# A change to a kernel

A Trainium2 kernel in raw Bass. Each change is traced through the code before it is run; then its result is given, and at the end why.

## The inputs

From the reference program:

~~~python
D_MODEL = 2048
BATCH = 1
SEQ = 256
DEPTH = 2
N_A_LAYERS = DEPTH // 2
N_B_LAYERS = DEPTH - N_A_LAYERS
Q_BLOCK = 128
ROPE_THETA = 10000.0
NORM_EPS = 1e-6
MLA_HEADS = 12
MLA_NOPE_DIM = 128
MLA_ROPE_DIM = 64
MLA_V_DIM = 128
Q_LORA_RANK = 512
KV_LORA_RANK = 512
DIFF_HEADS = 6
DIFF_HEAD_DIM = 128
DIFF_V_DIM = 2 * DIFF_HEAD_DIM
MEM_TOKENS = 256
MEM_HEADS = 4
MEM_HEAD_DIM = 128
D_FF = 5632
CONV_WIDTH = 3
A_IN_WIDTH = Q_LORA_RANK + KV_LORA_RANK + MLA_ROPE_DIM + MEM_HEADS * MEM_HEAD_DIM
B_IN_WIDTH = DIFF_HEADS * 2 * DIFF_HEAD_DIM + MEM_HEADS * MEM_HEAD_DIM
A_OUT_WIDTH = MLA_HEADS * MLA_V_DIM + MEM_HEADS * MEM_HEAD_DIM
B_OUT_WIDTH = DIFF_HEADS * DIFF_V_DIM + MEM_HEADS * MEM_HEAD_DIM
SHARED_KV_WIDTH = DIFF_HEADS * (2 * DIFF_HEAD_DIM + DIFF_V_DIM)
kernel_name = 'hybrid_mla_diffattn_yoco_convffn'
~~~

The reference program's inputs, by name, type and shape:

~~~text
x: float32 [1, 256, 2048]
mem: float32 [1, 256, 2048]
positions: int32 [1, 256]
a_attn_norm_pre: float32 [1, 2048]
a_w_in: float32 [1, 2048, 1600]
a_q_norm: float32 [1, 512]
a_w_uq: float32 [1, 512, 2304]
a_kv_norm: float32 [1, 512]
a_w_ukv: float32 [1, 512, 3072]
a_mem_norm: float32 [1, 2048]
a_w_mem_kv: float32 [1, 2048, 1024]
a_w_o: float32 [1, 2048, 2048]
a_attn_norm_post: float32 [1, 2048]
shared_kv_norm: float32 [2048]
shared_w_kv: float32 [2048, 3072]
b_attn_norm_pre: float32 [1, 2048]
b_w_in: float32 [1, 2048, 2048]
b_lambda_q1: float32 [1, 128]
b_lambda_k1: float32 [1, 128]
b_lambda_q2: float32 [1, 128]
b_lambda_k2: float32 [1, 128]
b_subln: float32 [1, 256]
b_mem_norm: float32 [1, 2048]
b_w_mem_kv: float32 [1, 2048, 1024]
b_w_o: float32 [1, 2048, 2048]
b_attn_norm_post: float32 [1, 2048]
ffn_norm_pre: float32 [2, 2048]
ffn_w_in: float32 [2, 2048, 11264]
ffn_conv_w: float32 [2, 3, 11264]
ffn_conv_b: float32 [2, 11264]
ffn_w_out: float32 [2, 5632, 2048]
ffn_norm_post: float32 [2, 2048]
~~~

## The kernel

This version passes the check below. Parts that the changes do not touch are left out, as marked.

~~~python
import math
from contextlib import ExitStack
import numpy as np
import concourse.bass as bass
from concourse import mybir
P = 128
F32 = mybir.dt.float32
F32R = mybir.dt.float32r
BF16 = mybir.dt.bfloat16
I32 = mybir.dt.int32
ALU = mybir.AluOpType
ACT = mybir.ActivationFunctionType
AX = mybir.AxisListType.X
S = 256
M = 256
TT = S // P
D = 2048
KC = D // P
# ... lines 19 to 60 left out
FFN_PIECES = ((0, 0, 1024), (0, 1024, 1536), (1, 0, 256), (1, 256, 512), (1, 512, 1024),
              (0, 1536, 2048), (1, 1024, 2048))
SKV_PIECES = ((0, 0, 1024), (1, 0, 512), (1, 512, 1024), (0, 1024, 2048), (1, 1024, 2048))
PIECES_IN0, PIECES_SKV = 0, len(FFN_PIECES)
PIECES_IN1 = PIECES_SKV + len(SKV_PIECES)
PIECES_OUT = PIECES_IN1 + len(FFN_PIECES)
# ... lines 67 to 97 left out
def program(nc, x_in, mem_in, positions, inv_freq, w, vec, out):
    with ExitStack() as ctx:
        sem = lambda name: ctx.enter_context(nc.semaphore(name))
# ... lines 101 to 105 left out
        x = at("x", [P, TT, D], F32, X0)
# ... lines 107 to 111 left out
        y_f = at("y_f", [P, TT, D], F32, XT0)
        gain_f = at("gain_f", [P, D], F32, XT0 + 16 * KB)
# ... lines 114 to 117 left out
        mem = at("mem", [P, 2, D], F32, H0 + 64 * KB)
# ... lines 119 to 149 left out
        gain_ob = at("gain_ob", [P, D], F32, H0)
        probs = at("probs", [P, 2, 2, 512], F32, H0 + 12 * KB)
        pT = at("pT", [P, 2, 512], F32, H0 + 20 * KB)
        y_o = at("y_o", [P, TT, D], F32, H0 + 24 * KB)
        gain_o = at("gain_o", [P, D], F32, H0 + 80 * KB)
# ... lines 155 to 163 left out
        ident = at("ident", [P, P], F32, m + 512)
        diag = at("diag", [P, TT, P], F32, m + 1024)
        rstd_row = at("rstd_row", [P, S], F32, m + 1024)
# ... lines 167 to 176 left out
        rstd = at("rstd", [P, TT], F32, m + 4544)
# ... lines 178 to 182 left out
        ones = at("ones", [P, P], F32, m + 4704)
# ... lines 184 to 197 left out
        ps = ctx.enter_context(nc.psum_tensor("ps", [P, 8, 512], F32))
# ... lines 199 to 216 left out
        consts_ready = sem("consts_ready")
        pool_step = sem("pool_step")
        tr_ready = sem("tr_ready")
        tr_copied = sem("tr_copied")
        tr_hi = sem("tr_hi")
        tr_lo = sem("tr_lo")
        sq_ready = sem("sq_ready")
# ... lines 224 to 226 left out
        diag_ready = sem("diag_ready")
# ... lines 228 to 342 left out
        def _(pool):
            nc.gpsimd.memset(eps[:, :], EPS).then_inc(eps_ready, 1)
            nc.gpsimd.memset(ident[:, :], 0.0).then_inc(pool_step, 1)
# ... lines 346 to 348 left out
            for t, ready in ((ident, ident_ready), (ident_b, consts_ready)):
# ... lines 350 to 355 left out
            nc.gpsimd.memset(ones[:, :], 1.0).then_inc(consts_ready, 1)
# ... lines 357 to 367 left out
        def _(pe):
# ... lines 369 to 372 left out
            def product(s0, steps, tile_no, xhi, xlo, parts, width=512, chunks=2, per=0, i=None,
# ... lines 374 to 381 left out
                for k, parts_now in turns:
# ... lines 383 to 390 left out
                    for c in range(chunks):
# ... lines 392 to 396 left out
                        for mode, bank, o0, on, tok, cols in parts_now:
                            rows = RD if bank >= 4 else P
                            dst = ps[0:rows, bank if bank >= 4 else pair + bank, o0:o0 + on]
                            first = n_ch == 0 and bank not in seen
                            seen.add(bank)
# ... lines 402 to 465 left out
                         (lambda a, k=k: a[:, k * P:(k + 1) * P])) for k in range(4)]
            def kv_parts():
                ks = [("T", 0, 256 * h, 256, every,
                       (lambda a, h=h: a[:, 256 * h:256 * h + P])) for h in range(2)]
                pick = lambda a: a.rearrange("p (h n) -> p h n", h=2)[:, :, P:2 * P]
                return ks + [("N", 1, 256 * t, 256, tok_t[t], pick) for t in range(TT)]
            def uq_parts():
                return [("T", k // 2, 256 * (k % 2), 256, every,
                         (lambda a, k=k: a[:, k * P:(k + 1) * P])) for k in range(3)]
            done = {"C": 0, "N": 0}
            items_done = [0]
            def phase_free():
                if done["N"]:
                    pe.wait_ge(tr_lo, done["N"])
                if done["C"]:
                    pe.wait_ge(tr_copied, done["C"])
                if items_done[0]:
                    pe.wait_ge(o_lo, items_done[0])
            def norm_group(src, g, diag=diag, tiles=range(TT)):
                for c in range(2):
                    for t in tiles:
                        f0 = (2 * g + c) * P
                        mm = nc.tensor.matmul(ps[:, 4 + g % 4, 256 * c + P * t:256 * c + P * t + P],
                                              src[:, t, f0:f0 + P], diag[:, t, :],
                                              start=True, stop=True, skip_group_check=True)
                if TT - 1 in tiles:
                    mm.then_inc(tr_ready, 1)
            def norm_transpose(src, chunks, diag_no, diag=diag):
                phase_free()
                pe.wait_ge(diag_ready, diag_no)
                for g in range(chunks // 2):
                    if g >= 4:
                        pe.wait_ge(tr_lo, done["N"] + g - 3)
                    norm_group(src, g, diag)
                done["N"] += chunks // 2
            def plain_transpose(src, g, tiles):
                for c in range(2):
                    for t in tiles:
                        f0, o0 = (2 * g + c) * P, 256 * c + P * t
                        mm = nc.tensor.transpose(ps[:, 4 + g % 4, o0:o0 + P], src[:, t, f0:f0 + P],
                                                 ident[:, :])
# ... lines 507 to 516 stand in the diff
                pe.wait_ge(rope_ready, rope_no)
                for k, src in enumerate(blocks):
                    mm = nc.tensor.transpose(ps[:, bank, P * k:P * (k + 1)], src, ident[:, :])
                mm.then_inc(tr_ready, 1)
                done["C"] += 1
            rot = scratch[:, 0].rearrange("p a b -> p (a b)")
            def unrotated_transpose(bank, buffer, rows, raw_no):
                pe.wait_ge(raw_ready, raw_no)
                for t in range(TT):
                    mm = nc.tensor.transpose(ps[:, bank, P * t:P * t + rows],
                                             pe_raw[0:rows, buffer, P * t:P * (t + 1)],
                                             ident[0:rows, 0:rows])
                mm.then_inc(unrotated, 1)
            def attend_a():
                items, n = ITEMS_A, len(ITEMS_A)
                phase_free()
                pe.wait_ge(pair_act, OA_T)
                pe.wait_ge(pair_dve, OA_T)
                def scores(t):
                    kind, h = items[t]
                    if t >= 4:
                        pe.wait_ge(e_ready, t - 3)
                    b = t % 4
                    for q in range(TT):
                        if kind == "mem":
                            mm = nc.tensor.matmul(ps[:, b, 256 * q:256 * q + M],
                                                  qmT_a[:, h, q * P:(q + 1) * P], kmT_a[:, h, :],
                                                  start=q == 0, stop=True, skip_group_check=True)
                            continue
                        nk = (q + 1) * P
                        dst = ps[:, b, P * q:P * q + nk]
                        nc.tensor.matmul(dst, qnT[:, h, q * P:(q + 1) * P], kT_a[:, h, 0:nk],
                                         start=q == 0, stop=False, skip_group_check=True)
                        nc.tensor.matmul(dst, qpT[:, h // 2, q * P:(q + 1) * P],
                                         kpT[:, h % 2, 0:nk], start=False, stop=False,
                                         skip_group_check=True)
                        mm = causal(b, q)
                    mm.then_inc(s_ready, 1)
                def transposes(t):
                    kind, h = items[t]
                    pe.wait_ge(p_ready, t + 1)
                    if t >= 2:
# ... lines 559 to 585 left out
            def causal(bank, q):
                return nc.tensor.matmul(ps[:, bank, P * 2 * q:P * 2 * q + P], ident_b[:, :],
                                        mask_b[:, :], start=False, stop=True,
                                        skip_group_check=True)
            def probs_transpose(kind, src, bank):
# ... lines 591 to 594 left out
                for a, b in moves:
                    mm = nc.tensor.transpose(ps[:, bank, b:b + P], src[:, a:a + P], ident[:, :])
# ... lines 597 to 634 left out
                probs_transpose("diff" if t < BH else "mem", probs_b(t)[:, 0, :], PT_BANK_B)
            def outputs_b(t):
                pe.wait_ge(pT_copied, T0_B + t + 1)
                pe.wait_ge(o_lo, T0_B + t)
                p, dst = pT_b(t), ps[:, OUT_BANK_B, :]
                if t < BH:
                    nc.tensor.matmul(dst[:, 0:VD], p[:, 0:P], v_b[:, 0, t, :], start=True,
                                     stop=True, skip_group_check=True)
                    nc.tensor.matmul(dst[:, VD:2 * VD], p[:, P:2 * P], v_b[:, 0, t, :],
                                     start=False, stop=False, skip_group_check=True)
                    mm = nc.tensor.matmul(dst[:, VD:2 * VD], p[:, 2 * P:3 * P], v_b[:, 1, t, :],
                                          start=False, stop=True, skip_group_check=True)
                else:
                    mm = mem_output(dst, vm_b, t - BH, p)
                mm.then_inc(o_ready, 1)
            def sub_transpose(h, base_n):
                pe.wait_ge(on_scaled, h + 1)
                if h >= 2:
                    pe.wait_ge(tr_lo, base_n + h - 1)
                for c in range(2):
                    for t in range(TT):
                        o0 = 256 * c + P * t
                        mm = nc.tensor.transpose(ps[:, FREE_B[h % 2], o0:o0 + P],
                                                 o_nat[:, h, t, P * c:P * (c + 1)], ident[:, :])
                mm.then_inc(tr_ready, 1)
            def keep_busy(n):
                for _ in range(n):
                    nc.tensor.matmul(ps[:, WARM_BANK, 0:P], ident_b[:, :], ident_b[:, :], start=True,
                                     stop=True, skip_group_check=True)
            pe.wait_ge(consts_ready, 1)
            keep_busy(14)
            pe.wait_ge(gains_landed, 16)
            pe.wait_ge(ident_ready, 1)
            nc.tensor.transpose(ps[:, 3, 0:N_GAIN], gain_rows[0:N_GAIN, :],
                                ident[0:N_GAIN, 0:N_GAIN]).then_inc(tr_ready, 1)
            def mem_group(g):
                pe.wait_ge(mem_landed[MEM_PIECE_OF[g]], 16)
                if g >= 4:
                    pe.wait_ge(tr_lo, g - 3)
                plain_transpose(mem, g, range(TT)).then_inc(tr_ready, 1)
            def after_first(k):
                if k + MEM_AHEAD < DSTEPS:
# ... lines 677 to 683 stand in the diff
                    pe.wait_ge(tr_lo, DSTEPS)
                    for layer in range(2):
                        for j in range(4):
                            mm = nc.tensor.transpose(ps[:, 5 + layer, 88 * j:88 * (j + 1)],
                                                     conv_rows[:, layer, j, :],
                                                     ident[0:2 * FC, 0:2 * FC])
                        mm.then_inc(tr_ready, 1)
            keep_busy(10)
            mem_group(0)
            keep_busy(24)
            product(MEMA, DSTEPS, MEMA_T, mT_hi, mT_lo, kv_parts(),
                    late=[(k, None, tr_lo, k + 1) for k in range(DSTEPS)], after=after_first,
                    between=lambda k: k == 0 and mem_group(1))
            product(MEMA + DSTEPS, DSTEPS, MEMA_T + 1, mT_hi, mT_lo, kv_parts(),
                    after=conv_transposes)
            done["N"], done["C"] = DSTEPS, 4
            product(MEMB, DSTEPS, MEMB_T, mT_hi, mT_lo, kv_parts())
            phase_free()
            for t in range(TT):
                pe.wait_ge(x_landed[t], 16)
            base_n = done["N"]
            def x_group(g):
                if g >= 4:
                    pe.wait_ge(tr_lo, base_n + g - 3)
                x_transpose(g, range(TT)).then_inc(tr_ready, 1)
            product(MEMB + DSTEPS, DSTEPS, MEMB_T + 1, mT_hi, mT_lo, kv_parts(), after=x_group)
            done["N"] += DSTEPS
            product(QLAT, DSTEPS, QLAT_T, xT_hi, xT_lo, n_parts(),
                    late=[(k, None, tr_lo, base_n + k + 1) for k in range(DSTEPS)])
            kpe_parts = [("T", 7, 0, 256, every, (lambda a: a[:, LORA:KVW]))]
            product(KVLAT, KC, KVLAT_T, xT_hi, xT_lo, n_parts() + kpe_parts, width=KVW, chunks=1)
            norm_transpose(lat[:, 0], 4, 2)
            product(QMEM, DSTEPS, QMEM_T, xT_hi, xT_lo, t_parts(),
                    after=lambda k: k == 1 and unrotated_transpose(6, 0, RD, 1))
            norm_transpose(lat[:, 1], 4, 3, diag_kv)
            rope_transpose(6, [rot[:, P * t:P * (t + 1)] for t in range(TT)], 1)
            qpe_blocks = [rot[:, P * t:P * (t + 1)] for t in range(TT)]
            for j in range(6):
                product(UQ + j * LSTEPS, LSTEPS, UQ_T + j, latq_hi, latq_lo, uq_parts(), width=384,
                        after=lambda k: k == 0 and j > 0 and
                        unrotated_transpose(7, (j - 1) % 2, P, 1 + j))
# ... lines 725 to 740 left out
                    for j in range(2):
                        product(s0 + j * steps, steps, t0 + j, xhi, xlo, n_parts(),
                                per=2 * steps, i=i, per_t=2, late=late if j == 0 else (),
                                first_chunk=first_chunk, hold=HOLD if j == 1 else 0)
            h_count = [0]
            def ffn_in(s_in, t_in, pieces, diag_no):
                phase_free()
                pe.wait_ge(x_piece, pieces + 1)
                base_n = done["N"]
                done["N"] += DSTEPS + 1
                done["C"] += 1
                def first_group(t):
                    for c in range(2):
                        mm = nc.tensor.transpose(ps[:, 4 + t, P * c:P * (c + 1)],
                                                 x[:, t, P * c:P * (c + 1)], ident[:, :])
                    mm.then_inc(tr_ready, 1)
                def group(g, tiles):
                    for c in range(2):
                        for t in tiles:
                            f0, o0 = (2 * g + c) * P, 256 * c + P * t
                            mm = nc.tensor.transpose(ps[:, FFN_BANK[g], o0:o0 + P],
                                                     x[:, t, f0:f0 + P], ident[:, :])
                    return mm
                first_group(0)
                group(1, [0])
                group(2, [0])
                pe.wait_ge(x_piece, pieces + 3)
                first_group(1)
                tiles = lambda j, **kw: merged_product(s_in + j * DSTEPS, t_in + j, 4 * (j % 2), **kw)
                def second_group(k):
                    if k == 0:
                        pe.wait_ge(x_piece, pieces + 4)
                        group(1, [1]).then_inc(tr_ready, 1)
                def between(k):
                    if k == 0:
                        pe.wait_ge(x_piece, pieces + 5)
                        group(2, [1]).then_inc(tr_ready, 1)
                        pe.wait_ge(tr_lo, base_n + 1)
                        group(3, range(TT)).then_inc(tr_ready, 1)
                    if k == 2:
                        pe.wait_ge(x_piece, pieces + len(FFN_PIECES))
                    if 2 <= k < 6:
# ... lines 783 to 789 stand in the diff
                      late=[(k, tr_lo, base_n + k + 2) for k in range(DSTEPS)], after=between,
                      halfway=second_group)
                pe.wait_ge(tr_copied, done["C"])
                with pe.Fori(0, FJ - 1) as i:
                    for j in (1, 2):
                        tiles(j, per=2 * DSTEPS, i=i, per_t=2)
                tiles(2 * FJ - 1)
                h_count[0] += FJ
                pe.wait_ge(h_lo, h_count[0] - 1)
            pe.wait_ge(o_lo, items_done[0] - 2)
            wide_product(OA, OA_T, DSTEPS, xT_hi, xT_lo, [(DSTEPS - 1, None, o_lo, items_done[0])])
            ffn_in(IN0, IN0_T, PIECES_IN0, 4)
            def skv_transposes(k, part):
                if part == 1 and k == FSTEPS - 2:
                    phase_free()
                    pe.wait_ge(x_piece, PIECES_SKV + 1)
                    for g in range(4):
                        x_transpose(g, [0]).then_inc(tr_ready, 1)
            for j in range(4):
                product(OUT0 + j * FSTEPS, FSTEPS, OUT0_T + j, hT_hi, hT_lo, n_parts(),
                        late=[(FSTEPS - 2, None, h_lo, h_count[0])] if j == 0 else (),
                        hold=HOLD if j % 2 else 0, turn_done=skv_transposes if j == 3 else None)
            skv_n = done["N"]
            done["N"] += 12
            def skv_groups(k, part):
                if part == 0 and k in (LEAD - 2, LEAD - 1):
                    a = k - LEAD + 2
                    pe.wait_ge(x_piece, PIECES_SKV + 2 + a)
                    for g in (2 * a, 2 * a + 1):
                        x_transpose(g, [1]).then_inc(tr_ready, 1)
                if part == 1 and k < LEAD:
                    if k == 0:
                        pe.wait_ge(x_piece, PIECES_SKV + len(SKV_PIECES))
                    x_transpose(4 + k, range(TT)).then_inc(tr_ready, 1)
            kb_blocks = [rot[:, 512 * t + P * g:512 * t + P * (g + 1)]
                         for g in range(2) for t in range(TT)]
            skv_tile = lambda j, **kw: product(SKV + j * DSTEPS, DSTEPS, SKV_T + j, xbT_hi, xbT_lo,
                                               n_parts(), **kw)
            c0 = groups_before(T_KB, "C")
            skv_tile(0, lead=LEAD, turn_done=skv_groups,
                     late=[(k, 0, tr_lo, skv_n + k + 1) for k in range(LEAD)] +
                     [(k, 1, tr_lo, skv_n + 4 + k + 1) for k in range(LEAD)] +
# ... lines 832 to 927 left out
        def _(act):
# ... lines 929 to 958 left out
            def root(width, t0=0, t1=TT):
                count["std"] += 1
                act.wait_ge(ss_ready, count["std"])
                nc.scalar.activation(nrm[:, 2 + t0:2 + t1], nrm[:, t0:t1], ACT.Sqrt,
                                     bias=eps[:, :], scale=1.0 / width).then_inc(std_ready, 1)
            squared = scratch[:, :, :, :].rearrange("p a b c -> p (a b c)").bitcast(BF16)
            unused = lambda k, n: squared[:, 1024 * k:1024 * k + n]
            def squares(pieces):
                for k, (src, col) in enumerate(pieces):
                    a = nc.scalar.activation(unused(2 * k, src.free_size()), src, ACT.Square,
                                             accum_out=col)
                a.then_inc(sq_ready, 1)
# ... lines 971 to 982 left out
            def copy_transposed(dst, bank):
                count["tr"] += 1
                act.wait_ge(tr_ready, count["tr"])
                nc.scalar.activation(dst, ps[:, bank, 0:dst.free_size()], ACT.Copy)\
                    .then_inc(tr_copied, 1)
# ... lines 988 to 991 left out
            copy_transposed(gcol[:, 0:N_GAIN], 3)
# ... lines 993 to 1000 left out
            for g in range(1, DSTEPS):
                mem_hi(g)
                if g == 4:
# ... lines 1004 to 1007 left out
                    a.then_inc(sq_ready, 1)
                if g == 6:
                    root(D)
                splits_to(MEMA + g + 2)
            copy_transposed(rstd_row[:, :], 4)
# ... lines 1013 to 1024 left out
            act.wait_ge(diag_ready, 1)
# ... lines 1026 to 1034 left out
            for layer in range(2):
                copy_transposed(conv[:, layer].rearrange("p j c -> p (j c)"), 5 + layer)
# ... lines 1037 to 1042 left out
            root(D)
# ... lines 1044 to 1049 left out
            def latent_epilogue(k, t, s_end):
                act.wait_ge(step_used, s_end)
                pr = 2 * (t % 2)
                nc.scalar.activation(lat[:, k, 0, :], ps[:, pr, :], ACT.Copy, scale=rstd[:, 0:1])\
# ... lines 1054 to 1057 left out
                root(LORA)
            def to_turn(dst, src):
                return nc.scalar.activation(dst, src, ACT.Copy).then_inc(raw_ready, 1)
            def raw_epilogue(t, width, s_end):
                act.wait_ge(step_used, s_end)
                pr = 2 * (t % 2)
                for u in range(TT):
                    a = nc.scalar.activation(rawv[:, u, 0:width], ps[:, pr + u, 0:width], ACT.Copy,
                                             scale=rstd[:, u:u + 1])
# ... lines 1067 to 1083 left out
            for j in range(6):
                splits_to(UQ + (j + 1) * LSTEPS + AHEAD)
                if j:
                    copy_transposed(qpT[:, j - 1, :], 4 + (j - 1) % 2)
# ... lines 1088 to 1094 left out
            for j in range(6):
                splits_to(UKV + (j + 1) * LSTEPS + AHEAD)
                if j == 0:
                    copy_transposed(qpT[:, 5, :], 5)
                kv_epilogue(UKV_T + j, kT_a, slice(2 * j, 2 * j + 2), UKV + (j + 1) * LSTEPS)
            def exps(t, kind, bank, dst, scale):
                cuts = ((0, 256), (256, 512)) if kind == "mem" else ((0, P), (P, 3 * P))
                for j in range(2 if kind == "diff" else 1):
                    for q, (a, z) in enumerate(cuts):
                        sc = scale if kind != "mem" else rstd_mem[:, q:q + 1]
                        e = nc.scalar.activation(
                            dst[:, j, a:z], ps[:, bank(t, j), a:z], ACT.Exp, scale=sc,
# ... lines 1107 to 1174 left out
            def wide_epilogue(s0, t0, steps):
# ... lines 1176 to 1186 left out
                def last_tile(t):
                    return nc.scalar.activation(squared[:, 512 * t:512 * (t + 1)],
                                                ps[:, 2 * ((t0 + 3) % 2) + t, :],
                                                ACT.Square, accum_out=ssp[:, t, 3:4])
                count["held"] += 2
                act.wait_ge(first_bank_done, count["held"])
                last_tile(0).then_inc(bank_squared, 1)
                root(D, 0, 1)
                return lambda: last_tile(1).then_inc(pair_act, 1)
            def square_x(t, half, pieces):
                if t == half == 0:
                    act.wait_ge(x_piece, pieces)
                cols = slice(1024 * half, 1024 * (half + 1))
                return nc.scalar.activation(unused(2 * t + half, 1024), x[:, t, cols], ACT.Square,
                                            accum_out=ssp[:, t, half:half + 1])
            def hand_over_to_ffn(last_tile, s_in, gain, pieces):
                splits_to(s_in + 3)
                act.wait_ge(step_used, s_in)
                last_tile()
                root(D, 1, 2)
                reach = {1: 4, 3: 5, 4: 6, 5: 7, 6: 8, 7: 9}
                def first_hi(t):
                    tok = slice(P * t, P * (t + 1))
                    for c in range(2):
                        a = nc.scalar.activation(xT_hi[:, c, tok], ps[:, 4 + t, P * c:P * (c + 1)],
                                                 ACT.Copy, scale=gcol[:, gain + c:gain + c + 1])
                    return a
                def hi(g):
                    for c in range(2):
                        ch = 2 * g + c
                        a = nc.scalar.activation(
                            xT_hi[:, ch, :], ps[:, FFN_BANK[g], 256 * c:256 * c + S], ACT.Copy,
                            scale=gcol[:, gain + ch:gain + ch + 1])
                    return a
                def transposed():
                    count["tr"] += 1
                    act.wait_ge(tr_ready, count["tr"])
                transposed()
                first_hi(0).then_inc(tr_hi, 1)
                for g in range(DSTEPS):
                    transposed()
# ... lines 1228 to 1238 stand in the diff
                    act.wait_ge(tr_ready, count["tr"])
                    tok = slice(0, S) if t is None else slice(P * t, P * (t + 1))
                    src = ps[:, 4 + g % 4, :].rearrange("p (c n) -> p c n", c=2)
                    nc.scalar.activation(xbT_hi[:, 2 * g:2 * g + 2, tok], src[:, :, tok], ACT.Copy)\
                        .then_inc(tr_hi, 1)
                splits_to(SKV + 3)
                hi(0, 0)
                act.wait_ge(step_used, SKV)
                last_tile()
                hi(1, 0)
                root(D, 1, 2)
                hi(2, 0)
                hi(3, 0)
                splits_to(SKV + 4)
                for g in range(4):
                    hi(g, 1)
                for g in range(4, DSTEPS):
                    splits_to(SKV + g + 1)
                    hi(g)
                    a = square_x((g - 4) // 2, g % 2, PIECES_SKV + len(SKV_PIECES))
                a.then_inc(sq_ready, 1)
                root(D)
            def ffn_epilogues(layer, s_in, t_in, g_count):
                splits_to(s_in + CUT)
                def correction(i, j):
                    act.wait_ge(step_used, val(s_in + (j + 1) * DSTEPS, 2 * DSTEPS, i))
                    nc.scalar.activation((u_gate, u_value)[j][:, :, :],
                                         ps[:, 4 * j:4 * j + 4, S:2 * S], ACT.Copy).then_inc(pair_act, 1)
                def first_tap(i, j):
                    act.wait_ge(u_ready, val(2 * g_count + j + 1, 2, i))
                    for m4 in range(4):
                        ch = i * 4 + (m4 + j * FC)
                        a = nc.scalar.activation(
                            scratch[:, j, m4, :], (u_gate, u_value)[j][:, m4, :],
                            ACT.Identity, scale=conv[:, layer, 2, bass.ds(ch, 1)],
                            bias=conv[:, layer, 3, bass.ds(ch, 1)])
                    a.then_inc(tap_ready, 1)
                def gate(i):
                    act.wait_ge(pair_dve, val(t_in + 1, 2, i))
                    nc.scalar.activation(scratch[:, 0], scratch[:, 0],
                                         ACT.Gelu_apprx_tanh).then_inc(gate_ready, 1)
# ... lines 1280 to 1302 left out
            for j in range(BH):
# ... lines 1304 to 1306 left out
                if j:
                    copy_transposed(kT_b[:, 2 * j - 2:2 * j, :].rearrange("p h s -> p (h s)"),
                                    4 + (j - 1) % 2)
                raw_epilogue(SKV_T + j, 256, SKV + (j + 1) * DSTEPS)
            def query_copies(j):
                for q in range(2):
                    h0 = 4 * j + 2 * q
                    copy_transposed(qT_b[:, h0:h0 + 2, :].rearrange("p h s -> p (h s)"), FREE_B[q])
            s2, s3 = BQ + 2 * DSTEPS, BQ + 3 * DSTEPS
            splits_to(BQ + DSTEPS + AHEAD)
            copy_transposed(kT_b[:, 10:12, :].rearrange("p h s -> p (h s)"), 5)
# ... lines 1318 to 1390 left out
            root(D, 1, 2)
        @blk.vector
        def _(dve):
# ... lines 1394 to 1399 left out
            count = {"N": 0, "sq": 0, "std": 0, "gain": 0, "bank": 0}
            def split(s, per=0, i=None):
# ... lines 1402 to 1413 left out
                if i is None and gain_in_split(s):
                    for c in range(2):
# ... lines 1416 to 1418 left out
                        d = nc.vector.scalar_tensor_tensor(
                            out=w_lo[:, s % R, cols], in0=w_raw[:, s % R, cols],
                            scalar=gcol[:, row:row + 1], in1=w_hi[:, s % R, cols].bitcast(F32),
                            op0=ALU.mult, op1=ALU.subtract)
# ... lines 1423 to 1438 left out
            def diagonal(dst, tiles=range(TT)):
                for t in tiles:
                    d = nc.vector.tensor_scalar(dst[:, t, :], ident[:, :], nrm[:, 4 + t:5 + t], None,
                                                ALU.mult)
                d.then_inc(diag_ready, 1)
            def norm(parts, dst=diag):
                count["sq"] += 1
                dve.wait_ge(sq_ready, count["sq"])
# ... lines 1447 to 1449 left out
            def split_transposes(chunks, targets, following=None, start=3):
                for g in range(chunks // 2):
                    count["N"] += 1
                    dve.wait_ge(tr_hi, count["N"])
                    for g0, hi, lo in targets:
                        for c in range(2):
                            ch = 2 * g + c
                            d = nc.vector.scalar_tensor_tensor(
                                out=lo[:, ch, :], in0=ps[:, 4 + g % 4, 256 * c:256 * c + S],
                                scalar=gcol[:, g0 + ch:g0 + ch + 1], in1=hi[:, ch, :].bitcast(F32),
                                op0=ALU.mult, op1=ALU.subtract)
# ... lines 1461 to 1463 left out
            def angles_and_lambda():
                dve.wait_ge(rope_landed, 16 * N_ROPE)
                link(nc.vector.tensor_copy(pos_f[:, :], pos_i[:, :]))
                for t in range(TT):
                    d = nc.vector.tensor_scalar(angle[:, t, :], freq[:, :], pos_f[:, t:t + 1], None,
                                                ALU.mult)
                link(d)
                for k, quarter in ((0, 0.25), (1, 0.0)):
                    d = nc.vector.tensor_scalar(turns[:, k], angle[:, :, :], 1.0 / (2 * math.pi), quarter,
                                                ALU.mult, ALU.add)
# ... lines 1474 to 1476 left out
                for k in range(2):
                    d = nc.vector.scalar_tensor_tensor(
                        out=rope_k[:, k], in0=turns[:, k], scalar=-TWO_PI[0], in1=angle[:, :, :],
                        op0=ALU.mult, op1=ALU.add)
                link(d)
                for part in TWO_PI[1:]:
                    link(nc.vector.scalar_tensor_tensor(
                        out=rope_k[:, :], in0=turns[:, :], scalar=-part, in1=rope_k[:, :],
                        op0=ALU.mult, op1=ALU.add))
# ... lines 1486 to 1489 left out
                link(nc.vector.tensor_tensor(lr[:, :, 0, :], lr[:, :, 0, :], lr[:, :, 1, :], ALU.mult))
# ... lines 1491 to 1502 left out
            for g in range(1, DSTEPS):
                mem_lo(g)
                if g == 4:
                    dve.wait_ge(mem_landed[len(MEM_PIECES) - 1], 16)
                    for t in range(2):
                        nc.vector.tensor_tensor_reduce(
                            out=squared[:, 1024 * t:1024 * (t + 1)], in0=mem[:, t, 1024:2048],
                            in1=mem[:, t, 1024:2048], scale=1.0, scalar=0.0, op0=ALU.mult,
                            op1=ALU.add, accum_out=ssp[:, t, 1:2]).then_inc(sq_dve, 1)
                splits_to(MEMA + g + 2)
                if g == 5:
                    dve.wait_ge(sq_dve, 2)
                    count["sq"] += 1
                    dve.wait_ge(sq_ready, count["sq"])
                    sums(2)
                if g == 6:
# ... lines 1519 to 1521 left out
                    diagonal(diag)
            dve.wait_ge(tr_copied, 1)
            g0 = GAIN_ROWS["subln"]
            link(nc.vector.tensor_scalar(gcol[:, g0:g0 + 2], gcol[:, g0:g0 + 2], 1.0 - LAMBDA_INIT,
                                         None, ALU.mult))
            def mem_k_epilogue(t, kT, heads, s_end):
                dve.wait_ge(step_used, s_end)
                nc.vector.tensor_tensor(kT[:, heads, :],
                                        ps[:, 2 * (t % 2), :].rearrange("p (h m) -> p h m", h=2),
                                        rstd_row[:, :].unsqueeze(1).to_broadcast([P, 2, M]),
                                        ALU.mult).then_inc(pair_dve, 1)
# ... lines 1533 to 1548 left out
            dve.wait_ge(sq_ready, count["sq"])
# ... lines 1550 to 1553 left out
            nc.vector.reciprocal(rstd[:, :], nrm[:, 2:4]).then_inc(rstd_ready, 1)
            dve.wait_ge(rstd_ready, 1)
            link(nc.vector.tensor_scalar(rstd_mem[:, :], rstd[:, :], SCALE_B, None, ALU.mult))
# ... lines 1557 to 1563 left out
            def rotate(semaphore, value, row, width, c0, half, twice=False, src=None):
# ... lines 1565 to 1574 left out
                d = nc.vector.tensor_tensor(tr[:, :, :, a], xs[:, :, :, b], sin, ALU.mult)
                if not twice:
                    d.then_inc(pair_dve, 1)
                nc.vector.tensor_tensor(tr[:, :, :, b], xs[:, :, :, a], sin, ALU.mult)
                nc.vector.tensor_tensor(xr[:, :, :, a], xs[:, :, :, a], cos, ALU.mult)
                link(nc.vector.tensor_tensor(xr[:, :, :, b], xs[:, :, :, b], cos, ALU.mult))
# ... lines 1581 to 1587 left out
            def latent_epilogue(k, t, s_end, dst):
                dve.wait_ge(step_used, s_end)
                nc.vector.tensor_scalar(lat[:, k, 1, :], ps[:, 2 * (t % 2) + 1, :], rstd[:, 1:2], None,
                                        ALU.mult).then_inc(pair_dve, 1)
                norm(1, dst)
            splits_to(KVLAT + AHEAD)
            latent_epilogue(0, QLAT_T, KVLAT, diag)
# ... lines 1595 to 1600 left out
            for t in range(TT):
                d = nc.vector.tensor_scalar(raw[:, P * t:P * t + RD], ps[:, 6, P * t:P * t + RD],
                                            rstd[:, t:t + 1], None, ALU.mult)
# ... lines 1604 to 1616 left out
            def maxima(t, kind, bank, scale):
                m4 = stat[:, t % 4, :]
                if kind == "mem":
                    n = 2
                    d = nc.vector.reduce_max(
                        m4[:, 0:2], ps[:, bank(t, 0), :].rearrange("p (q n) -> p q n", q=2), axis=AX)
                else:
                    n = 4 if kind == "diff" else 2
                    for j in range(n // 2):
                        for q, (a, z) in enumerate(((0, P), (P, 3 * P))):
                            d = nc.vector.reduce_max(m4[:, 2 * j + q:2 * j + q + 1],
                                                     ps[:, bank(t, j), a:z], axis=AX)
                link(d)
                if kind == "mem":
                    nc.vector.scalar_tensor_tensor(
                        out=m4[:, 0:n], in0=m4[:, 0:n], scalar=-1.0, in1=rstd_mem[:, :],
                        op0=ALU.mult, op1=ALU.mult).then_inc(max_ready, 1)
                    return
                nc.vector.tensor_scalar(m4[:, 0:n], m4[:, 0:n], -scale, None, ALU.mult)\
                    .then_inc(max_ready, 1)
            def normalise(t, kind, h, p):
                m4 = stat[:, t % 4, :]
                cuts = ((0, 256), (256, 512)) if kind == "mem" else ((0, P), (P, 3 * P))
                if kind == "diff":
                    link(nc.vector.reciprocal(inv_sum[:, h, :], m4[:, 4:8]))
                    link(nc.vector.scalar_tensor_tensor(
                        out=m4[:, 6:8], in0=inv_sum[:, h, 2:4], scalar=neglam[:, 0:1],
                        in1=m4[:, 4:6], op0=ALU.mult, op1=ALU.mult))
                    for q, (a, z) in enumerate(cuts):
                        d = nc.vector.scalar_tensor_tensor(
                            out=p[:, 0, a:z], in0=p[:, 1, a:z], scalar=m4[:, 6 + q:7 + q],
                            in1=p[:, 0, a:z], op0=ALU.mult, op1=ALU.add)
                else:
                    link(nc.vector.reciprocal(m4[:, 4:6], m4[:, 4:6]))
                    for q, (a, z) in enumerate(cuts):
                        d = nc.vector.tensor_scalar(p[:, 0, a:z], p[:, 0, a:z],
                                                    m4[:, 4 + q:5 + q], None, ALU.mult)
# ... lines 1654 to 1678 left out
            def output_b(t):
                dve.wait_ge(o_hi, T0_B + t + 1)
                src = ps[:, OUT_BANK_B, :]
                if t < BH:
                    for q in range(TT):
                        d = nc.vector.tensor_scalar(
                            o_nat[:, t, q, :], src[:, VD * q:VD * (q + 1)],
                            inv_sum[:, t, q:q + 1], None, ALU.mult)
# ... lines 1687 to 1692 left out
            def sub_scale(h):
                inverse = osum[:, 2, 2 * h:2 * h + 2].unsqueeze(2)
                nc.vector.tensor_tensor(o_nat[:, h], o_nat[:, h],
                                        inverse.to_broadcast([P, TT, VD]), ALU.mult)\
                    .then_inc(on_scaled, 1)
            def sub_lo(h):
                count["N"] += 1
                dve.wait_ge(tr_hi, count["N"])
                for c in range(2):
                    g0 = GAIN_ROWS["subln"] + c
                    d = nc.vector.scalar_tensor_tensor(
                        out=xT_lo[:, 2 * h + c, :], in0=ps[:, FREE_B[h % 2], 256 * c:256 * c + S],
                        scalar=gcol[:, g0:g0 + 1], in1=xT_hi[:, 2 * h + c, :].bitcast(F32),
                        op0=ALU.mult, op1=ALU.subtract)
                d.then_inc(tr_lo, 1)
            attend_a()
            def wide_epilogue(s0, t0, steps, y, gain):
                count["gain"] += 1
                end = s0 + 4 * steps
                for j in range(3):
# ... lines 1713 to 1717 left out
                    nc.vector.tensor_tensor(
                        y[:, :, cols], ps[:, pr:pr + 2, :],
                        gain[:, cols].unsqueeze(1).to_broadcast([P, TT, 512]), ALU.mult)\
                        .then_inc(pair_dve, 1)
                splits_to(end)
                def last_tile(t):
                    return nc.vector.tensor_tensor(y[:, t, 1536:2048],
                                                   ps[:, 2 * ((t0 + 3) % 2) + t, :],
                                                   gain[:, 1536:2048], ALU.mult)
                count["bank"] += 1
                dve.wait_ge(bank_squared, count["bank"])
# ... lines 1729 to 1731 left out
                def piece(t, a, z):
                    cols = slice(a, z)
                    nc.vector.scalar_tensor_tensor(
                        out=x[:, t, cols], in0=y[:, t, cols], scalar=nrm[:, 4 + t:5 + t],
                        in1=x[:, t, cols], op0=ALU.mult, op1=ALU.add).then_inc(x_piece, 1)
# ... lines 1737 to 1740 left out
            def x_statistics(no):
                count["sq"] += 1
                dve.wait_ge(sq_ready, count["sq"])
                sums(2)
                count["std"] += 1
                dve.wait_ge(std_ready, count["std"])
                nc.vector.reciprocal(rstd[:, :], nrm[:, 2:4]).then_inc(rstd_ready, 1)
                dve.wait_ge(rstd_ready, no)
            def hand_over_to_ffn(stage, s_in, t_in, gain, no, copies):
                piece, sum_last, last_tile = stage
                p = FFN_PIECES
                def first_lo(t):
                    tok = slice(P * t, P * (t + 1))
                    for c in range(2):
                        d = nc.vector.scalar_tensor_tensor(
                            out=xT_lo[:, c, tok], in0=ps[:, 4 + t, P * c:P * (c + 1)],
                            scalar=gcol[:, gain + c:gain + c + 1],
                            in1=xT_hi[:, c, tok].bitcast(F32), op0=ALU.mult, op1=ALU.subtract)
                    return d
                def lo(g):
                    for c in range(2):
                        ch = 2 * g + c
                        d = nc.vector.scalar_tensor_tensor(
                            out=xT_lo[:, ch, :], in0=ps[:, FFN_BANK[g], 256 * c:256 * c + S],
                            scalar=gcol[:, gain + ch:gain + ch + 1],
                            in1=xT_hi[:, ch, :].bitcast(F32), op0=ALU.mult, op1=ALU.subtract)
                    return d
                def high_done():
                    count["N"] += 1
                    dve.wait_ge(tr_hi, count["N"])
                piece(*p[0])
                splits_to(s_in + 2)
                piece(*p[1])
                sum_last()
                last_tile()
                inverse_std(1, 2)
                piece(*p[2])
                piece(*p[3])
                high_done()
                first_lo(0).then_inc(tr_lo, 1)
                reach = {1: 3, 2: 4, 3: 5, 4: 6, 5: 7, 6: 8, 7: 9}
                for g in range(DSTEPS):
                    high_done()
                    (lo(g) if g else first_lo(1)).then_inc(tr_lo, 1)
                    if g == 0:
                        piece(*p[4])
                    if g == 2:
                        piece(*p[6])
                    if g in reach:
                        splits_to(s_in + reach[g])
# ... lines 1791 to 1801 stand in the diff
                p = SKV_PIECES
                def lo(g, t=None):
                    count["N"] += 1
                    dve.wait_ge(tr_hi, count["N"])
                    tok = slice(0, S) if t is None else slice(P * t, P * (t + 1))
                    src = ps[:, 4 + g % 4, :].rearrange("p (c n) -> p c n", c=2)
                    ch = slice(2 * g, 2 * g + 2)
                    nc.vector.tensor_tensor(xbT_lo[:, ch, tok], src[:, :, tok],
                                            xbT_hi[:, ch, tok].bitcast(F32), ALU.subtract)\
                        .then_inc(tr_lo, 1)
                piece(*p[0])
                splits_to(SKV + 1)
                lo(0, 0)
                splits_to(SKV + 2)
                sum_last()
                lo(1, 0)
                inverse_std(1, 2)
                splits_to(SKV + 3)
                lo(2, 0)
                piece(*p[1])
                splits_to(SKV + 4)
                lo(3, 0)
                piece(*p[2])
                lo(0, 1)
                lo(1, 1)
                last_tile()
                lo(2, 1)
                lo(3, 1)
                dve.wait_ge(pair_dve, SKV_T)
                piece(*p[3])
                piece(*p[4])
                for g in range(4, DSTEPS):
                    splits_to(SKV + g + 1)
                    lo(g)
                x_statistics(3)
                link(nc.vector.tensor_scalar(rstd_mem[:, :], rstd[:, :], SCALE_B, None, ALU.mult))
            def ffn_epilogues(layer, s_in, t_in, g_count):
                before = linked[0]
                def corrected(i, j):
                    dve.wait_ge(pair_act, val(t_in + j + 1, 2, i))
                    u = (u_gate, u_value)[j]
                    link(nc.vector.tensor_tensor(u[:, :, :], ps[:, 4 * j:4 * j + 4, 0:S], u[:, :, :],
                                                 ALU.add), i * 4)
                    nc.vector.tensor_tensor(u[:, :, :], u[:, :, :],
                                            rstd_row[:, :].unsqueeze(1).to_broadcast([P, 4, S]),
                                            ALU.mult).then_inc(u_ready, 1)
                def other_taps(i, j):
                    dve.wait_ge(tap_ready, val(2 * g_count + j + 1, 2, i))
                    for shift in (1, 2):
                        for m4 in range(4):
# ... lines 1852 to 1854 left out
                            d = nc.vector.scalar_tensor_tensor(
                                out=c, in0=u, scalar=conv[:, layer, 2 - shift, bass.ds(ch, 1)],
                                in1=c, op0=ALU.mult, op1=ALU.add)
# ... lines 1858 to 1860 left out
                def gate_times_value(i):
                    dve.wait_ge(pair_dve, val(t_in + 2, 2, i))
                    dve.wait_ge(gate_ready, val(g_count + 1, 1, i))
                    nc.vector.tensor_tensor(scratch[:, 1], scratch[:, 0], scratch[:, 1], ALU.mult)\
# ... lines 1865 to 1891 left out
            for j in range(BH):
# ... lines 1893 to 1895 left out
                for t in range(TT):
                    nc.vector.tensor_scalar(v_b[:, t, j, :], ps[:, pr + t, 256:512],
                                            rstd[:, t:t + 1], None, ALU.mult)
# ... lines 1899 to 2000 left out
def kernel(**inputs):
# ... lines 2002 to 2023 left out
    out = nc.dram_tensor("out_0", (1, S, D), F32, kind="ExternalOutput").ap()
# ... lines 2025 to 2027 left out
~~~

## The check

Each version is built for the chip and then run in the instruction-level simulator with its race detector on. The run must end, and the outputs must be finite and agree with the reference within bounds. A version can fail by a data race, a semaphore race, a deadlock, NaN or inf, wrong values, a read of memory that it has not written, or a refusal by the build. The simulator fills memory that was never written with NaN and refuses most reads of bytes that still belong to an earlier tile.

## Change 1, to the kernel above

~~~diff
--- before.py
+++ after.py
@@ -507,10 +507,10 @@
                 return mm
             def x_transpose(g, tiles):
                 return plain_transpose(x, g, tiles)
-            def token_row(diag_no):
+            def token_row(diag_no, bank):
                 pe.wait_ge(diag_ready, diag_no)
                 pe.wait_ge(consts_ready, 3)
-                nc.tensor.matmul(ps[:, 4, 0:S], ones[:, :],
+                nc.tensor.matmul(ps[:, bank, 0:S], ones[:, :],
                                  diag[:, :, :].rearrange("p t n -> p (t n)"), start=True,
                                  stop=True, skip_group_check=True).then_inc(tr_ready, 1)
             def rope_transpose(bank, blocks, rope_no):
@@ -677,7 +677,7 @@
                     mem_group(k + MEM_AHEAD)
                 if k == DSTEPS - 2:
                     pe.wait_ge(tr_lo, 5)
-                    token_row(1)
+                    token_row(1, 4)
             def conv_transposes(k):
                 if k == DSTEPS // 2:
                     pe.wait_ge(conv_landed, 16)
@@ -783,7 +783,7 @@
                         pe.wait_ge(tr_lo, base_n + k)
                         group(2 + k, range(TT)).then_inc(tr_ready, 1)
                     if k == DSTEPS - 2:
-                        token_row(diag_no)
+                        token_row(diag_no, 5)
                 pe.wait_ge(pair_act, t_in)
                 pe.wait_ge(pair_dve, t_in)
                 tiles(0, early=[(k, tr_hi, base_n + k + 2) for k in range(DSTEPS)],
@@ -1228,11 +1228,13 @@
                     (hi(g) if g else first_hi(1)).then_inc(tr_hi, 1)
                     if g in reach:
                         splits_to(s_in + reach[g])
-                    if g >= 4:
-                        a = square_x((g - 4) // 2, g % 2, pieces + len(FFN_PIECES))
-                a.then_inc(sq_ready, 1)
-                root(D)
-                copy_transposed(rstd_row[:, :], 4)
+                    if 2 <= g < 6:
+                        a = square_x((g - 2) // 2, g % 2, pieces + len(FFN_PIECES))
+                    if g == 5:
+                        a.then_inc(sq_ready, 1)
+                    if g == 6:
+                        root(D)
+                copy_transposed(rstd_row[:, :], 5)
             def hand_over_to_skv(last_tile):
                 def hi(g, t=None):
                     count["tr"] += 1
@@ -1791,11 +1793,12 @@
                     if g == 1:
                         dve.wait_ge(pair_dve, t_in)
                         piece(*p[5])
-                x_statistics(no)
-                for t in range(TT):
-                    d = nc.vector.tensor_scalar(diag[:, t, :], ident[:, :], rstd[:, t:t + 1], None,
-                                                ALU.mult)
-                d.then_inc(diag_ready, 1)
+                    if g == 6:
+                        x_statistics(no)
+                        for t in range(TT):
+                            d = nc.vector.tensor_scalar(diag[:, t, :], ident[:, :], rstd[:, t:t + 1],
+                                                        None, ALU.mult)
+                        d.then_inc(diag_ready, 1)
                 dve.wait_ge(tr_copied, copies)
             def hand_over_to_skv(stage):
                 piece, sum_last, last_tile = stage
~~~

### Trace

1. The diff, hunk by hunk.
- `token_row(diag_no, bank)`: the output moves from `ps[:, 4, 0:S]` to `ps[:, bank, 0:S]`.
- The memory call becomes `token_row(1, 4)`, so its bank is unchanged.
- The `ffn_in` call becomes `token_row(diag_no, 5)` at k = DSTEPS-2 = 6 (KC = 16, DSTEPS = 8).
- ACT hand-over: the four `square_x` calls move from g = 4..7 to g = 2..5. The `sq_ready` increment moves to g = 5, `root(D)` to g = 6, and the copy into `rstd_row` reads bank 5.
- DVE hand-over: `x_statistics(no)` and the two writes of `diag` with the `diag_ready` increment move inside the loop at g = 6, before `lo(7)`.

2. Does bank 5 still hold transposes when the token row is written? The `FFN_BANK` table is left out, but the waits constrain it. `tr_lo` reaches base_n+1 at `first_lo(0)`, base_n+2 at `first_lo(1)`, and base_n+g+2 at `lo(g)`. The first groups take banks 4 and 5. Groups 1 and 2 start on PE without waiting for either to be freed, and tile 0 takes banks 0 to 3, so they must use 6 and 7. Group 3 waits base_n+1, which frees only bank 4. Group 4 (k = 2) waits base_n+2, which frees bank 5. Groups 5, 6 and 7 wait base_n+3, +4 and +5, that is `lo(1)`, `lo(2)` and `lo(3)`, giving 6, 7 and 4. Bank 5 is likely not group 7's, because group 7's own wait is base_n+5 and bank 5 holds group 4 until base_n+6. So group 4 is likely the last transpose there.

3. Is the overwrite of bank 5 ordered with its readers? `hi(4)` increments `tr_hi`, DVE waits on it in `high_done()` before `lo(4)`, and DVE writes `diag` only after `lo(6)`. PE executes `pe.wait_ge(diag_ready, diag_no)` before the matmul, so both readers of bank 5 have ended. The old bank 4 would now be wrong, since `lo(7)` may still read group 7 there. The move to 5 goes with the earlier `diag`. By the Trainium skill's page on PSUM, collisions and the `start=True` clearing of written bits are per bank and quadrant. Reading bank 4 in `hi(7)` or `lo(7)` while PE writes bank 5 is therefore not a collision, and no open accumulation group lies in bank 5.

4. Are the `tr_ready` counts still paired? Per hand-over, PE increments for `first_group(0)` (1), `first_group(1)` (2), groups 1, 2 and 3 (3, 4, 5), groups 4 to 7 at k = 2..5 (6 to 9), and the token row at k = 6 (10). ACT waits once before the loop, eight times inside, and once in `copy_transposed`: the tenth is the token row. The copy reads bank 5, matching the writer.

5. Can ACT hang at g = 2? `square_x(0, 0, ...)` waits `x_piece` at pieces+7. DVE issues p[0] to p[3] before its loop, p[4] at g = 0, p[5] at g = 1 and p[6] at g = 2. DVE's trip g = 2 needs the fourth `tr_hi`, which ACT's `hi(2)` increments before the squares. DVE's trip g = 1 calls `splits_to(s_in + 3)`; ACT already reached s_in+3 before the loop and s_in+4 at g = 1. p[5] waits on `pair_dve`, incremented by DVE itself. p[6] comes before DVE's `splits_to(s_in + 4)`. Nothing there needs ACT beyond `hi(2)`, so the wait ends.

6. Indices of the squares: g = 2, 3, 4, 5 give (t, half) = (0,0), (0,1), (1,0), (1,1). All four halves are covered, and `a` at g = 5 is the last. They read `x` after all seven pieces; PE only reads `x` at the same time. They write `ssp[:, t, 0:2]`. Could DVE's `sum_last()` still be reading `ssp`? It is issued before p[2], and pieces 0 and 1 use the inverse for the norm whose sum ends with it for token tile 1; `piece(*p[2])` depends on `inverse_std(1, 2)`, and the awaited seventh `x_piece` lies behind that. This order is closed by the `x_piece` wait. The throwaway destination `unused` is in `scratch`, already the target of `last_tile` on ACT; the next FFN user shown is `first_tap`, after the hand-over.

One wording to correct: pieces 0 and 1 are on token tile 0 and do not need the sum of tile 1; only p[2] onward does. The conclusion stands.

7. Is there a cycle at g = 6? ACT: eighth `tr_hi`, `splits_to(s_in+8)`, then `root(D)` waits `ss_ready`. DVE: waits the eighth `tr_hi`, `lo(6)`, `splits_to(s_in+8)`, then waits `sq_ready` (from ACT g = 5), sums, and waits `std_ready`. ACT's splits precede its root, so DVE's splits are not blocked by it, and DVE's sums precede its wait for the root. Counts of `sq_ready`, `ss_ready` and `std_ready` keep their order: `root(D, 1, 2)` comes before, one full root after.

PE side: `token_row` runs after step 6, whose `tr_hi` and `tr_lo` waits are both at base_n+8, both before the g = 6 statistics. Group 7 was issued at k = 5. Before the change PE stood at the same point until after `lo(7)` and ACT's `splits_to(s_in+9)`, so ring slots for splits up to s_in+7 depend on no later PE step. The split bodies are left out, but this bound follows from that older, longer wait. No cycle.

8. `nrm`, `rstd`, `diag` and `rstd_row`. `sums(2)` overwrites `nrm[:, 0:2]` after `inverse_std` had waited on the root. No piece remains that reads `nrm[:, 4:6]`, as p[6] was at g = 2. `diag` and `rstd_row` share m + 1024: ACT writes `rstd_row` only after the token row's `tr_ready`, by which PE has read `diag`. The older `rstd_row` of a previous FFN was read by DVE itself in `corrected`, and DVE's later wait on `pair_dve` in `gate_times_value` covers that read. DVE then waits `tr_copied` before reading the new row.

9. What did the old order also guard? Formerly `tr_copied` implied `lo(7)` had ended, and `pe.wait_ge(tr_copied, done["C"])` came before tile 1 writes banks 4 to 7. Now it does not imply that. Is bank 4 then open to a race with `lo(7)`? Tile 0's `late` list has (7, tr_lo, base_n+9), exactly the increment of `lo(7)`, so PE waits for it within tile 0. The ACT copy out of bank 5 is covered by `tr_copied`. Closed.

10. Call sites: two calls of `token_row` are printed and both pass a bank; whether an omitted line calls it cannot be seen, but the diff covers every line it alters. The operands keep their shapes; a [128, 256] fp32 output fits one bank.

11. Weighing: the riskiest new access is the token row in bank 5 while group 7 is still being read. It is closed by group 7's place in bank 4 and by `pe.wait_ge(diag_ready, diag_no)` behind `lo(4)`; the weakened `tr_copied` is covered by the `late` wait at base_n+9. No fault was found, so the forecast is a pass, with residual doubt on the omitted split bodies and the bank table.

Verdict before the run: it passes the check (chance of passing: 90 in 100).

### Result

The version passed the check. It also gave the right result on a Trainium2 chip.

## Why change 1 passed

A near version failed with a data race:

~~~text
PsumBankConflict: PSUM bank conflict (core 0): PE WRITE(ps) and the earlier Activation READ(ps) both use PSUM bank 4, partitions 0-31, and nothing orders them: the earlier instruction is Activation instruction #361 and engine PE is only synchronized with Activation instructions through #359.
Prior Instruction I-10252 : ACT Activation out=[dt.float32r@xT_50_set+3840:[[8192, 128], [1, 256]]] in=[dt.float32@ps_set+2304:[[4096, 128], [1, 256]], 0, dt.float32@gcol_104_set+95:[[128, 128], [1, 1]], 0] func=ActivationFunctionType.Copy  update:S[tr_hi]++1
[cut]
~~~

From that version to this one:

~~~diff
--- before.py
+++ after.py
@@ -508,8 +508,8 @@
             def x_transpose(g, tiles):
                 return plain_transpose(x, g, tiles)
-            def token_row(diag_no):
+            def token_row(diag_no, bank):
                 pe.wait_ge(diag_ready, diag_no)
                 pe.wait_ge(consts_ready, 3)
-                nc.tensor.matmul(ps[:, 4, 0:S], ones[:, :],
+                nc.tensor.matmul(ps[:, bank, 0:S], ones[:, :],
                                  diag[:, :, :].rearrange("p t n -> p (t n)"), start=True,
                                  stop=True, skip_group_check=True).then_inc(tr_ready, 1)
@@ -678,5 +678,5 @@
                 if k == DSTEPS - 2:
                     pe.wait_ge(tr_lo, 5)
-                    token_row(1)
+                    token_row(1, 4)
             def conv_transposes(k):
                 if k == DSTEPS // 2:
@@ -784,5 +784,5 @@
                         group(2 + k, range(TT)).then_inc(tr_ready, 1)
                     if k == DSTEPS - 2:
-                        token_row(diag_no)
+                        token_row(diag_no, 5)
                 pe.wait_ge(pair_act, t_in)
                 pe.wait_ge(pair_dve, t_in)
@@ -1235,5 +1235,5 @@
                     if g == 6:
                         root(D)
-                copy_transposed(rstd_row[:, :], 4)
+                copy_transposed(rstd_row[:, :], 5)
             def hand_over_to_skv(last_tile):
                 def hi(g, t=None):
~~~

The riskiest place is the token row, which the earlier `diag` lets PE issue before group 7's readers have ended. `diag_ready` is now incremented at `if g == 6:`, after `lo(6)` but before `lo(7)`. PE's wait on it therefore says nothing about `hi(7)` or `lo(7)`. Group 7 is in bank 4; group 4, the last in bank 5, is already read by `hi(4)` and `lo(4)`. `token_row(diag_no, 5)`, with the copy from bank 5, keeps the matmul off the bank in use.

The near version still wrote bank 4. Its message shows an Activation read of `ps_set+2304`, which is bank 4, column 256, into `xT_50_set+3840`, which is chunk 15: the second half of `hi(7)`. It names only a PE write, most likely the token row. PE is synchronized through #359 and the read is #361; `root(D)` two instructions earlier fits #359, reaching PE through DVE and `diag_ready`. In the kernel before the change, `diag` was written after the whole loop, so `diag_ready` covered `hi(7)` and `lo(7)`.

The rule is in the PSUM page and the message: two engines on one bank and quadrant must be ordered, even at disjoint columns.

The trace in hindsight. Steps 2 and 3 decided it: they derived group 7 in bank 4 and group 4 in bank 5 from the waits, and said bank 4 would now be wrong. The near message confirms group 7's bank. No step's conclusion is false. Step 6 first tied pieces 0 and 1 to tile 1 and then corrected that, but its "only p[2] onward does" still overlooks that p[5], `(0, 1536, 2048)`, is on token tile 0; the order it argues for rests on p[2] and is unaffected. Recounted: ten `tr_ready` increments against ten ACT waits, `lo(g)` at base_n+g+2, `lo(7)` at base_n+9. Steps 2, 7 and 9 rested partly on left-out lines: `FFN_BANK`, the split bodies and `merged_product`. The simulator pass settles those doubts for the simulator; the chip run separately gave the right result.

To carry over. When a producer's semaphore is moved earlier in a loop, list which later reads its old position also ordered, and check that whatever waits on it writes no PSUM bank those reads still use, even at other columns.
